# A change to a kernel

A Trainium2 kernel in Tile. Each change is traced through the code before it is run; then its result is given, and at the end why.

## The inputs

From the reference program:

~~~python
D_MODEL = 1024
BATCH = 1
SEQ = 512
DEPTH = 1
GRID_W = 64
HEAD_DIM = 64
N_Q_HEADS = 8
N_KV_HEADS = 2
Q_PER_KV = N_Q_HEADS // N_KV_HEADS
ATTN_WIDTH = N_Q_HEADS * HEAD_DIM
KV_WIDTH = N_KV_HEADS * HEAD_DIM
Q_BLOCK = 128
ROPE_THETA = 10000.0
AXIAL_DIM = HEAD_DIM // 2
SSD_D_INNER = D_MODEL
SSD_HEADDIM = 64
SSD_HEADS = SSD_D_INNER // SSD_HEADDIM
SSD_GROUPS = 2
SSD_HEADS_PER_GROUP = SSD_HEADS // SSD_GROUPS
SSD_STATE = 128
CONV_K = 5
CHUNK = 128
CONV_CH = SSD_D_INNER + 2 * SSD_GROUPS * SSD_STATE
N_BRANCH = 2
D_FF = ((8 * D_MODEL // 3 + 255) // 256) * 256
EPS = 1e-6
IN_SPLITS = (ATTN_WIDTH, KV_WIDTH, KV_WIDTH, SSD_D_INNER, CONV_CH, 2 * SSD_HEADS, N_BRANCH * D_MODEL)
D_IN_PROJ = sum(IN_SPLITS)
kernel_name = "hybrid_gqa_ssd_gated_sandwich_block"
_drawn_inputs = setup_inputs
def setup_inputs(seed: int = 0) -> dict:
    key = jax.random.key(seed)
    ks = jax.random.split(key, 24)
    L = DEPTH
    nrm = lambda k, shape, fan_in: jax.random.normal(k, shape, jnp.float32) * fan_in ** -0.5
    gain = lambda k, shape: 1.0 + 0.05 * jax.random.normal(k, shape, jnp.float32)
    dt0 = jnp.exp(jax.random.uniform(ks[6], (2, L, SSD_HEADS), jnp.float32, math.log(1e-3), math.log(1e-1)))
    dt_bias = dt0 + jnp.log(-jnp.expm1(-dt0))
    a_log = jnp.log(jax.random.uniform(ks[7], (2, L, SSD_HEADS), jnp.float32, 1.0, 16.0))
    return {
        "x": jax.random.normal(ks[0], (BATCH, SEQ, D_MODEL), jnp.float32),
        "w_in": nrm(ks[1], (L, D_MODEL, D_IN_PROJ), D_MODEL),
        "q_norm": gain(ks[2], (L, HEAD_DIM)),
        "k_norm": gain(ks[3], (L, HEAD_DIM)),
        "conv_w": nrm(ks[4], (L, CONV_K, CONV_CH), CONV_K),
        "conv_b": 0.02 * jax.random.normal(ks[5], (L, CONV_CH), jnp.float32),
        "dt_bias_f": dt_bias[0],
        "dt_bias_b": dt_bias[1],
        "a_log_f": a_log[0],
        "a_log_b": a_log[1],
        "d_skip": 1.0 + 0.1 * jax.random.normal(ks[8], (L, SSD_HEADS), jnp.float32),
        "ssd_norm": gain(ks[9], (L, SSD_D_INNER)),
        "w_attn_proj": nrm(ks[10], (L, ATTN_WIDTH, D_MODEL), ATTN_WIDTH),
        "w_ssd_proj": nrm(ks[11], (L, SSD_D_INNER, D_MODEL), SSD_D_INNER),
        "w_out": nrm(ks[12], (L, D_MODEL, D_MODEL), D_MODEL),
        "norm1_pre": gain(ks[13], (L, D_MODEL)),
        "norm1_post": gain(ks[14], (L, D_MODEL)),
        "norm2_pre": gain(ks[15], (L, D_MODEL)),
        "norm2_post": gain(ks[16], (L, D_MODEL)),
        "w_gate_up": nrm(ks[17], (L, D_MODEL, 2 * D_FF), D_MODEL),
        "w_down": nrm(ks[18], (L, D_FF, D_MODEL), D_FF),
    }
def setup_inputs(seed=0):
    import zlib
    import numpy as np
    out = dict(_drawn_inputs(seed))
    spreads = {}
    factors = {'q_norm': 8.0, 'k_norm': 8.0, 'conv_b': 2.845}
    for name, (base, spread) in spreads.items():
        noise = np.random.default_rng([zlib.crc32(name.encode()), seed]).standard_normal(out[name].shape)
        drawn = base * np.exp(spread * noise) if base else spread * noise
        out[name] = __import__('jax').numpy.asarray(drawn.astype(out[name].dtype))
    for name, factor in factors.items():
        out[name] = (out[name] * factor).astype(out[name].dtype)
    return out
~~~

## The kernel

This version passes the check below. Parts that the changes do not touch are left out, as marked.

~~~python
import numpy as np
from contextlib import ExitStack
from itertools import chain
import concourse.bass as bass
import concourse.tile as tile
from concourse import mybir
F32 = mybir.dt.float32
F32R = mybir.dt.float32r
BF16 = mybir.dt.bfloat16
I32 = mybir.dt.int32
U32 = mybir.dt.uint32
AF = mybir.ActivationFunctionType
ALU = mybir.AluOpType
AX = mybir.AxisListType
PSUM = bass.MemoryType.PSUM
DRAM = bass.MemoryType.DRAM
P = 128
D = 1024
S = 512
NT = S // P
KD = D // P
HD = 64
NQ = 8
NKV = 2
DFF = 2816
NF = DFF // P
EPS = 1e-6
NG = 2
XBH = 4
KVH = (0, 1, 3)
RBK = (5, 2)
RK = 5
XAT = (0, 0, 2, 4, 6, 8, 8, 8, 8)
EARLY = 2
PIN = 9
WARM = 9
AHEAD = 2
C_TRIF, C_TRIB, C_ID, C_DEL, C_END = 0, 128, 256, 384, 392
R_DTB, R_AL, R_D, R_QK, R_END = 0, 32, 64, 80, 336
BLOCKS = ("A11", "A12", "A22", "R1", "R2", "R3", "R4")
class Halves:
    def __init__(self, tiles):
        self.tiles = tiles
    def __getitem__(self, at):
        p, c = at
        i = c.start // 512
        return self.tiles[i][p, c.start - 512 * i : c.stop - 512 * i]
class Block:
    def __init__(self, ctx, tc, a, out):
        self.tc, self.nc, self.a, self.out = tc, tc.nc, a, out
        self.V, self.A, self.G, self.T = tc.nc.vector, tc.nc.scalar, tc.nc.gpsimd, tc.nc.tensor
        pool = lambda name, bufs, **kw: ctx.enter_context(tc.tile_pool(name=name, bufs=bufs, **kw))
        self.cp = pool("cp", 1)
        self.tp = pool("tp", 6)
        self.wp = pool("wp", 3)
        self.mp = pool("mp", 1)
        self.early = ExitStack()
        self.bp = self.early.enter_context(tc.tile_pool(name="bp", bufs=4))
        self.sp = self.early.enter_context(tc.tile_pool(name="sp", bufs=1))
        self.pp = pool("pp", 2, space=PSUM)
        self.dp = pool("dp", 1, space=DRAM)
        self.n = 0
        self.wseq, self.wraw, self.wready = self.weights(), [], []
    def nm(self, s):
        self.n += 1
        return f"{s}_{self.n}"
    SLOTS = {"x": 14, "z": 8, "q": 15, "t": 17, "e": 25}
    def slot(self, tag, shape, dt=F32, name="s"):
        pool = self.mp if tag == "t" else self.sp
        return pool.tile([P] + list(shape), dt, tag=tag, name=self.nm(name), bufs=self.SLOTS[tag])
    def const(self, shape, dt=F32, name="c"):
        n = self.nm(name)
        return self.cp.tile(list(shape), dt, tag=n, name=n)
    def tiny(self, n, name="t", dt=F32):
        return self.tp.tile([P, 16], dt, tag=name, name=self.nm(name))[:, :n]
    def ps(self, tag):
        return self.pp.tile([P, 512], F32, tag=tag, name=self.nm(tag))
    def load(self, dst, src):
        self.nc.sync.dma_start(dst, src)
    def weights(self):
        a = self.a
        for k0, kn in ((0, 3), (3, 3), (6, 2)):
            yield a["w_kv"][:, k0 : k0 + kn, :], kn * 288, "v" if k0 == 0 else "g"
        for j in range(12):
            yield a["w_xbc"][j], 1024, "g"
        for n in range(2):
            for i in range(4):
                yield a["w_z"][n, i], 1024, "g"
        for j in range(2 * KD):
            yield a["w_g"][j], 1024, "g"
        for j in range(KD):
# ... lines 92 to 96 left out
    def wload(self):
        c = next(self.wseq, None)
        if c is not None:
            src, n, lo = c
            raw = self.wp.tile([P, 1024], F32, tag="raw", name=self.nm("raw"))
            self.load(raw[:, :n], src)
            self.wraw.append((raw, n, lo))
    def wnext(self):
        while len(self.wready) <= AHEAD and self.presplit():
            pass
        return self.wready.pop(0)
    def presplit(self):
        if not self.wraw:
            self.wload()
        if not self.wraw:
            return False
        raw, n, lo = self.wraw.pop(0)
        e = self.V if lo == "v" else self.G
        h, l = (self.wp.tile([P, 1024], F32R, tag=s, name=self.nm(s), bufs=4) for s in ("whi", "wlo"))
        self.A.copy(h[:, :n], raw[:, :n])
        e.tensor_tensor(l[:, :n], raw[:, :n], h[:, :n].bitcast(F32), ALU.subtract)
        self.wready.append((h, l))
        return True
    def square_sum(self, dst, src, scale=1.0):
        j = self.tp.tile([P, 512], BF16, tag="junk", name=self.nm("junk"), bufs=1)
        self.A.activation(j, src, AF.Square, scale=scale, accum_out=dst)
    def row_rstd(self, ss, dst, sqrt=False):
        V = self.V
        s2 = ss.rearrange("p (t i) -> p t i", i=2)
        v = self.tiny(NT, "rv")
        V.tensor_tensor(v, s2[:, :, 0], s2[:, :, 1], ALU.add)
        V.tensor_scalar(v, v, 1.0 / D, EPS, ALU.mult, ALU.add)
        V.tensor_copy(dst, self.rsqrt(v, NT, sqrt))
        diag = self.slot("t", [NT, P], name="diag")
        for t in range(NT):
            V.tensor_scalar(diag[:, t], self.ident, dst[:, t : t + 1], None, ALU.mult)
        return diag.rearrange("p t s -> p (t s)")
    def spread(self, diag, bank, tag):
        p = self.ps(bank)
        self.T.matmul(p, self.ones, diag, start=True, stop=True)
        row = self.slot(tag, [S], name="row")
        self.A.copy(row, p)
        return row
    def mm3(self, o, lh, ll, rh, rl, first, last):
        self.T.matmul(o, ll, rh, start=first, stop=False)
        self.T.matmul(o, lh, rl, start=False, stop=False)
        self.T.matmul(o, lh, rh, start=False, stop=last)
    def hilo(self, hi, lo, src):
        self.last_hi = self.A.copy(hi, src)
        self.V.tensor_tensor(lo, src, hi.bitcast(F32), ALU.subtract)
    def rsqrt(self, v, n, sqrt=False):
        V = self.V
        nv, y, t = (self.tiny(n, s) for s in ("rn", "ry", "rt"))
        V.tensor_scalar(nv, v, -0.5, None, ALU.mult)
        if sqrt:
            self.last_sqrt = self.A.activation(t, v, AF.Sqrt)
            V.reciprocal(y, t)
        return self.newton(v, nv, y, t, 1 if sqrt else 3)
    def newton(self, v, nv, y, t, steps):
        V = self.V
        if steps > 1:
            yi = y.bitcast(I32)
            V.tensor_scalar(yi, v.bitcast(I32), 1, None, ALU.arith_shift_right)
            V.tensor_scalar(yi, yi, -1, 0x5F3759DF, ALU.mult, ALU.add)
        for _ in range(steps):
            if v.shape[-1] == 1:
                V.tensor_scalar(t, y, y, nv, ALU.mult, ALU.mult)
            else:
                V.tensor_tensor(t, y, y, ALU.mult)
                V.tensor_tensor(t, t, nv, ALU.mult)
            V.scalar_tensor_tensor(y, t, 1.5, y, ALU.add, ALU.mult)
        return y
    def rms_cols(self, halves, sqrt=False, scale=1.0):
        V, A = self.V, self.A
        ss = self.tiny(2, "ss")
        for i, h in enumerate(halves):
            self.square_sum(ss[:, i : i + 1], h, scale)
            if i == 0:
                V.tensor_scalar(ss[:, 0:1], ss[:, 0:1], 1.0 / D, EPS, ALU.mult, ALU.add)
        v = self.tiny(1, "rv")
        V.tensor_scalar(v, ss[:, 1:2], 1.0 / D, ss[:, 0:1], ALU.mult, ALU.add)
        return self.rsqrt(v, 1, sqrt)
    def gain(self, name, tag):
        g = []
        for i in range(2):
            t = self.slot(tag, [512], name="gn")
            self.load(t, self.a[name][i * 512 : i * 512 + 512].partition_broadcast(P))
            g.append(t)
        return g
    def setup(self):
        V, A, G, T, a = self.V, self.A, self.G, self.T, self.a
# ... lines 188 to 190 left out
        raws = [self.wp.tile([P, 1024], F32, tag="raw", name=self.nm("raw")) for _ in range(3)]
        raws.append(Halves([self.slot("q", [512], name="raw") for _ in range(2)]))
        wh, wl = ([self.wp.tile([P, 1024], F32R, tag=n, name=self.nm(n), bufs=4) for _ in range(4)] for n in ("whi", "wlo"))
        gcol = self.const([P, KD], name="gcol")
        self.cst = cst = self.const([P, C_END], name="cst")
        self.ident = cst[:, C_ID : C_ID + P]
        half = lambda w, k: w[k // 2][:, k % 2 * 512 : k % 2 * 512 + 512]
        for k in range(KD):
            xT.append(self.slot("t", [S], name="xT"))
            self.load(xT[k], a["xT"][k * P : k * P + P])
            if k == 0:
                self.load(gcol, a["norm1_pre"])
            self.load(half(raws, k), a["w_q"][k // 2, :, k % 2 * 512 : k % 2 * 512 + 512])
            if k == 4:
                self.load(self.ident, a["cst"][:, C_ID : C_ID + P])
            for t, i in xs[XAT[k] : XAT[k + 1]]:
                self.load(x[t][i], a["x"][t * P : t * P + P, i * 512 : i * 512 + 512])
        for _ in range(3):
            self.wload()
        self.ones = self.const([P, P], name="ones")
        self.rstd = self.const([P, NT], name="rstd")
        ss = self.tiny(2 * NT, "ss")
        engines = {getattr(mybir.EngineType, n) for n in ("PE", "Activation", "DVE", "Pool")}
        with self.tc.manual_schedule(engines=engines):
            V.memset(self.ones, 1.0)
            A.activation(self.tiny(1, "rt"), self.ones[:, 0:1], AF.Sqrt)
            warm = self.ps("sa")
            for _ in range(WARM):
                T.matmul(warm[:, :P], self.ones, self.ones, start=True, stop=True)
            pq = [self.ps(("sc", "mm")[t % 2]) for t in range(NT)]
            for k in range(KD):
                xh.append(self.slot("q", [S], F32R, "xh"))
                xl.append(self.slot("x", [S], F32R, "xl"))
                A.mul(xh[k], xT[k], gcol[:, k : k + 1])
# ... lines 225 to 231 left out
            rb = self.ps("sa")
# ... lines 233 to 238 left out
        self.hT = [[self.bp.tile([P, 4, S], F32R, tag="b8", name=self.nm("hT")) for _ in range(2)] for _ in range(2)]
        q = [self.slot("t", [512], name="q") for _ in range(NT)]
        rbs = self.slot("t", [S], name="rbs")
        first = A.copy(rbs, rb)
# ... lines 243 to 269 left out
        return q
    def hk(self, T2, k, sl=slice(0, S)):
        return T2[0][k // 4][:, k % 4, sl], T2[1][k // 4][:, k % 4, sl]
    def rope_tables(self):
        V = self.V
# ... lines 275 to 280 left out
        for j, sc in ((0, HD ** -0.5), (1, 1.0)):
# ... lines 282 to 284 left out
        self.kT = [[self.slot("q", [S], F32R, "kT") for _ in range(2)] for _ in range(NKV)]
    def head_squares(self, src, i):
        sq = self.slot("t", [512], name="sq")
        self.A.activation(sq, src, AF.Square)
        self.V.tensor_reduce(self.hr[0][:, 8 * i : 8 * i + 8], self.hv(sq), AX.X, ALU.add)
    def head_rstd(self):
        ss, nv, y, t = self.hr
        self.V.tensor_scalar(ss, ss, 1.0 / HD, EPS, ALU.mult, ALU.add)
        self.V.tensor_scalar(nv, ss, -0.5, None, ALU.mult)
        self.newton(ss, nv, y, t, 3)
        self.hr = y
    def head_rope(self, src, cos, sin, nh, r):
        V = self.V
        n = nh * HD
        h3 = lambda z: z.rearrange("p (h d) -> p h d", h=nh)
        v5 = lambda z: z.rearrange("p (h e b d) -> p h e b d", h=nh, e=2, b=2)
        b1, b2 = self.slot("t", [n], name="b1"), self.slot("t", [n], name="b2")
        V.tensor_tensor(h3(b1), h3(src), cos, ALU.mult)
        for b in range(2):
            self.G.tensor_tensor(v5(b2)[:, :, :, b], v5(src)[:, :, :, 1 - b], sin(b), ALU.mult)
        V.tensor_tensor(b1, b1, b2, ALU.add)
        V.tensor_tensor(h3(b1), h3(b1), r.unsqueeze(2).to_broadcast([P, nh, HD]), ALU.mult)
        return h3(b1)
    def trr(self, dst, src):
        self.T.transpose(dst.bitcast(F32R), src, self.identr)
    def qrope(self, qs):
        V, A = self.V, self.A
# ... lines 312 to 322 left out
    def q_transposed(self, sts):
        V, A = self.V, self.A
        for h in range(NQ):
            p = self.ps("sb")
            for t in range(NT):
                self.trr(p[:, t * P : t * P + P], sts[t][h // 4][:, h % 4].rearrange("p e d -> p (e d)"))
            qT = self.slot("q", [S], F32R, "qT")
            (A.copy if h % 2 else V.tensor_copy)(qT, p)
            self.qT.append(qT)
    def kvproj(self):
        V, A, T, a = self.V, self.A, self.T, self.a
# ... lines 334 to 342 left out
        pks = [self.ps(tag) for tag in ("sb", "sb", "sa", "sa")]
# ... lines 344 to 354 left out
    def krope(self, kk):
        V, A = self.V, self.A
# ... lines 357 to 363 left out
        for half in range(2):
# ... lines 365 to 370 left out
    def k_transposed(self, sts):
        V, A = self.V, self.A
        for half in range(2):
            for e in range(2):
                p = self.ps("sb")
                for i in range(4):
                    self.trr(p[:, i * P : i * P + P], sts[half][e][:, i].rearrange("p e d -> p (e d)"))
                p4 = p.rearrange("p (t g s) -> p t g s", t=2, g=2)
                for g in range(NKV):
                    dst = self.kT[g][e][:, half * 256 : half * 256 + 256].rearrange("p (t s) -> p t s", t=2)
                    (A.copy if g else V.tensor_copy)(dst, p4[:, :, g])
    def decays(self):
        V, A, T = self.V, self.A, self.T
        new = lambda name: self.const([P, NT, 32], name=name)
        packs = []
        def tmp(name):
            i = len(packs) % 4
            if i == 0:
                packs.append(self.slot("t", [4, NT, 32], name="dk"))
            else:
                packs.append(packs[-1])
            return packs[-1][:, i]
# ... lines 393 to 396 left out
        A.activation(u, ax, AF.Exp, scale=-1.0)
# ... lines 398 to 414 left out
        p = self.ps("sc")
        af, ab = (z.rearrange("p (c h) -> p c h", c=NT) for z in (tmp("ab").rearrange("p c h -> p (c h)")[:, i : i + 64] for i in (0, 64)))
# ... lines 417 to 439 left out
        for st, src, j, o in ((stl, v, 2, 0), (str_, fg, 0, 2)):
# ... lines 441 to 447 left out
            p = self.ps("sc")
# ... lines 449 to 451 left out
    def xbc(self):
        V, A, T, a = self.V, self.A, self.T, self.a
# ... lines 454 to 457 left out
        for j in range(12):
            wh, wl = self.wnext()
            p = self.ps(("mm", "sc")[j // 2 % 2])
# ... lines 461 to 478 left out
            else:
                self.CT.append(u)
    def x_transposed(self, half, us):
        for c in range(NT):
            p = self.ps("sa")
            for i, u in enumerate(us):
                self.T.transpose(p[:, i * P : i * P + P], u[:, c * P : c * P + P], self.ident)
            (self.A.copy if c % 2 else self.V.tensor_copy)(self.xs[c][half], p)
    def b_transposed(self, u):
        p = self.ps("sa")
        for c in range(NT):
            self.T.transpose(p[:, c * P : c * P + P], u[:, c * P : c * P + P], self.ident)
        b = self.slot("x", [NT, P], name="Bt")
        self.A.copy(b, p.rearrange("p (c n) -> p c n", c=NT))
        self.Bt.append(b)
    def chan_major(self, p, wh, wl, hT, sl=slice(0, S), ks=range(KD), first=True, last=True):
        ks = list(ks)
        for k in ks:
            hh, hl = self.hk(hT, k, sl)
            c = slice(k * P, k * P + P)
            self.mm3(p[:, sl], wh[:, c], wl[:, c], hh, hl, first and k == ks[0], last and k == ks[-1])
# ... lines 500 to 504 left out
                p = self.ps("mm")
# ... lines 506 to 514 left out
    def softmax_rows(self, h):
        V, A, T = self.V, self.A, self.T
# ... lines 517 to 519 left out
            ps = self.ps("sa")
# ... lines 521 to 533 left out
    def transpose_probs(self, prs):
        pt = []
        for k in range(NT):
            pp = self.ps("sb")
            for t in range(NT):
                self.T.transpose(pp[:, t * P : t * P + P], prs[t][:, k * P : k * P + P], self.ident)
            d = self.slot("t", [S], name="pt")
            (self.A.copy if k % 2 else self.V.tensor_copy)(d, pp)
            pt.append(d)
        return pt
# ... lines 544 to 553 left out
                po = self.ps("sc")
# ... lines 555 to 563 left out
    def attn_proj(self):
        self.at = []
        for j in range(KD):
            wh, wl = self.wnext()
            p = self.ps("mm")
            for k in range(4):
                c = slice(k * P, k * P + P)
                self.mm3(p, wh[:, c], wl[:, c], *self.aT[k], k == 0, k == 3)
            at = self.slot("t", [S], name="at")
            self.A.copy(at, p)
            self.at.append(at)
    def spill(self, p):
        st = self.tp.tile([P, S], F32, tag="spill", name=self.nm("spill"), bufs=2)
        self.A.copy(st, p)
        n = self.nm("spd")
        d = self.dp.tile([P, S], F32, tag=n, name=n)
        self.load(d, st)
        return d
    def gates(self, js):
        for j in js:
            wh, wl = self.wnext()
            p = self.ps("mm")
            self.chan_major(p, wh, wl, self.hT)
            self.g_d[j] = self.spill(p)
            yield 5.2
    @staticmethod
    def hv(t):
        return t.rearrange("p (h d) -> p h d", h=8)
    def bch(self, t, c, d, g):
        return t[:, c, d * 16 + g * 8 : d * 16 + g * 8 + 8].unsqueeze(2).to_broadcast([P, 8, HD])
    def step(self, H, c, d, g):
        xw = self.slot("t", [512], name="xw")
        self.V.tensor_tensor(self.hv(xw), self.hv(self.xs[c][g]), self.bch(self.wst, c, d, g), ALU.mult)
        p = self.ps("sb")
        self.T.matmul(p, self.Bt[g][:, c], xw, start=True, stop=True)
        n = self.slot("t", [512], name="H")
        if H is None:
            self.A.copy(n, p)
        else:
            self.G.tensor_tensor(self.hv(n), self.hv(H), self.bch(self.dec, c, d, g), ALU.mult)
            self.V.tensor_tensor(n, n, p, ALU.add)
        return n
    def ssd_pre(self, c, g):
        V, A, T = self.V, self.A, self.T
        cc = slice(c * P, c * P + P)
        pcb = self.ps("sb")
        T.matmul(pcb[:, :P], self.BT[g][:, cc], self.CT[g][:, cc], start=True, stop=True)
        cb = self.slot("t", [2, P], name="cb")
        A.copy(cb[:, 0], pcb[:, :P])
        V.tensor_tensor(cb[:, 1], cb[:, 0], self.ident, ALU.mult)
        cd = self.tiny(1, "cd")
        V.tensor_reduce(cd, cb[:, 1], AX.X, ALU.add)
# ... lines 616 to 619 left out
    def ssd_decay(self, c, g, b, cb):
        V, A, T = self.V, self.A, self.T
# ... lines 622 to 626 left out
        r = self.R[c, b]
        pf, pb = self.ps("sa"), self.ps("sa")
        for p, d in ((pf, 0), (pb, 1)):
            rr = slice(d * 64 + g * 32, d * 64 + g * 32 + 32)
            T.matmul(p, self.lT[rr, c], r[rr], start=True, stop=True)
        E = self.slot("t", [4, P], name="E")
        pf4 = pf.rearrange("p (h l) -> p h l", h=4)
# ... lines 634 to 637 left out
    def ssd_combine(self, c, g, yd, dcol, H):
        V, G, T = self.V, self.G, self.T
        y = self.slot("q", [512], name="y")
        G.tensor_tensor(self.hv(y), self.hv(self.xs[c][g]), dcol.unsqueeze(2).to_broadcast([P, 8, HD]), ALU.mult)
        for d in range(2):
            if H[d] is None:
                continue
            po = self.ps("sb")
            T.matmul(po, self.CT[g][:, c * P : c * P + P], H[d], start=True, stop=True)
            t1 = self.slot("q", [512], name="t1")
            V.tensor_tensor(self.hv(t1), self.hv(po), self.bch(self.ecs, c, d, g), ALU.mult)
# ... lines 649 to 652 left out
    def ssd(self):
        V, T = self.V, self.T
        self.R = {}
        self.zss = self.const([P, 2 * NT], name="zss")
        hb = [[None, None] for _ in range(NT)]
        for c in range(NT - 1, 0, -1):
            for g in range(2):
                hb[c - 1][g] = self.step(hb[c][g], c, 1, g)
                yield 0.9
        hf = [None, None]
        units = [(c, g, b) for c in range(NT) for g in range(2) for b in range(2)]
        pre, E = {}, {}
        def ahead(i):
            if i < len(units):
                c, g, b = units[i]
                if b == 0:
                    pre[c, g] = self.ssd_pre(c, g)
                E[i] = self.ssd_decay(c, g, b, pre[c, g][0])
        ahead(0)
        for i, (c, g, b) in enumerate(units):
            ahead(i + 1)
            if b == 0:
                yd = self.ps("sc")
            for j in range(4):
                h = 4 * b + j
                T.matmul(yd[:, h * HD : h * HD + HD], E[i][:, j], self.xs[c][g][:, h * HD : h * HD + HD], start=True, stop=True)
            yield 1.6
            if b == 1:
# ... lines 681 to 688 left out
    def ssd_transposed(self):
        self.yT = [[self.bp.tile([P, 4, S], F32R, tag="b8", name=self.nm("yT")) for _ in range(2)] for _ in range(2)]
        for k in range(KD):
            p = self.ps(("sa", "sb")[k // 2 % 2])
            for c in range(NT):
                self.T.transpose(p[:, c * P : c * P + P], self.z[c][k // 4][:, (k % 4) * P : (k % 4) * P + P], self.ident)
            hi, lo = self.hk(self.yT, k)
            g = self.gssd[:, k : k + 1]
            self.A.mul(hi, p, g)
            self.V.scalar_tensor_tensor(lo, p, g, hi.bitcast(F32), ALU.mult, ALU.subtract)
    def y_rstd(self):
        diag = self.row_rstd(self.zss, self.rstd)
        self.ry = self.spread(diag, "sb", "t")
    def mix(self):
        V, A, G = self.V, self.A, self.G
        self.mT = []
        for j in range(KD):
            wh, wl = self.wnext()
            p = self.ps(("mm", "sc")[j % 2])
            self.chan_major(p, wh, wl, self.yT)
            ga, gs = (self.slot("q", [S], name=n) for n in ("ga", "gs"))
            at = self.at[j]
            for dst, src in ((ga, self.g_d[j]), (gs, self.g_d[KD + j])):
                self.load(dst, src)
            A.activation(ga, ga, AF.Sigmoid)
            A.activation(gs, gs, AF.Sigmoid)
# ... lines 715 to 717 left out
            V.tensor_tensor(gs, gs, at, ALU.add)
            hi, lo = self.slot("t", [S], F32R, "mTh"), self.slot("t", [S], F32R, "mTl")
            self.hilo(hi, lo, gs)
            self.mT.append((hi, lo))
    def banks8(self):
        return [[self.ps(tag) for _ in range(2)] for tag in ("sa", "sb", "mm", "sc")]
    def token_major8(self, nk, ntail, lhs, epilogue):
        po = self.banks8()
        w = []
        def one(k, t, n):
            hh, hl = lhs(k)
            wh, wl = w[k]
            tok, c = slice(t * P, t * P + P), slice(n * 512, n * 512 + 512)
            self.mm3(po[t][n], hh[:, tok], hl[:, tok], wh[:, c], wl[:, c], k == 0, k == nk - 1)
        for k in range(nk):
            w.append(self.wnext())
            if k < nk - ntail:
                for t in range(NT):
                    for n in range(2):
                        one(k, t, n)
        rest = None
        for t in range(NT):
            for n in range(2):
                for k in range(nk - ntail, nk):
                    one(k, t, n)
            if rest:
                rest()
            rest = epilogue(t, po[t])
        return rest
    def out_proj(self):
        V, A, G, T = self.V, self.A, self.G, self.T
        self.blk = {n: [self.sp.tile([P, 4, 256], F32R, tag="A", name=self.nm(n), bufs=14) for _ in range(2)] for n in BLOCKS}
        g1, g2 = self.gain("norm1_post", "e"), self.gain("norm2_pre", "e")
        self.x2_d = []
        self.xss = self.const([P, 2 * NT], name="xss")
        plain = {}
        def part(name, t, src, lo):
            hi, l = (b[:, :, t % 2 * P : t % 2 * P + P] for b in self.blk[name])
            s4 = src.rearrange("p (k s) -> p k s", k=4)
            A.copy(hi, s4)
            lo.tensor_tensor(l, s4, hi.bitcast(F32), ALU.subtract)
        def blocks(m, t):
            p = []
            for i in range(2):
                p.append(self.ps(("sa", "sb", "mm", "sc")[t]))
                for k in range(4):
                    T.transpose(p[i][:, k * P : k * P + P], m[i][:, k * P : k * P + P], self.ident)
            if t < 2:
                for i in range(2):
                    part(("A11", "A12")[i], t, p[i], V)
                    f = self.slot("e", [512], name="af")
                    A.copy(f, p[i])
                    plain[t, i] = f
                return
            a11, a12 = plain[t - 2, 0], plain[t - 2, 1]
            r = {n: self.slot("e", [512], name=n) for n in ("R1", "R2", "R3", "R4")}
            V.tensor_tensor(r["R3"], a11, p[0], ALU.subtract)
            part("R3", t, r["R3"], G)
            V.tensor_copy(r["R2"], p[0])
            V.tensor_tensor(r["R1"], p[1], r["R2"], ALU.subtract)
            V.scalar_tensor_tensor(r["R2"], r["R1"], -1.0, a11, ALU.mult, ALU.subtract)
            V.scalar_tensor_tensor(r["R4"], r["R2"], -1.0, a12, ALU.mult, ALU.subtract)
            part("R4", t, r["R4"], V)
            part("R2", t, r["R2"], G)
            part("A22", t, p[1], V)
            part("R1", t, r["R1"], G)
        def epilogue(t, po):
            x = [self.slot("e", [512], name="xr") for _ in range(2)]
            for i in range(2):
                self.load(x[i], self.a["x"][t * P : t * P + P, i * 512 : i * 512 + 512])
            m = [self.slot("e", [512], name="m") for _ in range(2)]
            r = self.rms_cols(po, sqrt=True)
            for i in range(2):
                V.tensor_tensor(m[i], po[i], g1[i], ALU.mult)
            for i in range(2):
                V.scalar_tensor_tensor(x[i], m[i], r, x[i], ALU.mult, ALU.add)
            n = self.nm("x2d")
            d = self.dp.tile([P, D], F32, tag=n, name=n)
            for i in range(2):
                self.load(d[:, i * 512 : i * 512 + 512], x[i])
            self.x2_d.append(d)
            for i in range(2):
                V.tensor_tensor(m[i], x[i], g2[i], ALU.mult)
            for i in range(2):
                self.square_sum(self.xss[:, 2 * t + i : 2 * t + i + 1], x[i])
            return lambda: blocks(m, t) if t != 2 else late.append((m, t))
        late = []
        rest = self.token_major8(KD, 4, lambda k: self.mT[k], epilogue)
        return (lambda: blocks(*late[0])), rest
    def product(self, dst, w, a, start):
        ah, al = self.blk[a]
        for k in range(4):
            c = slice(k * P, k * P + P)
            for i, (x, y) in enumerate(((w[1][:, c], ah), (w[0][:, c], al), (w[0][:, c], ah))):
                self.T.matmul(dst, x, y[:, k], start=start and k == 0 and i == 0, stop=k == 3 and i == 2, skip_group_check=True)
    def ffn(self, blocks2, blocks3):
        V, A, G = self.V, self.A, self.G
        self.act = []
        def prepare(j):
            raw = [self.wp.tile([P, 1024], F32, tag="raw", name=self.nm("raw")) for _ in range(2)]
            for i in range(2):
                self.load(raw[i], self.a["w_gu"][j, i])
            b11, b12, b22, b21 = raw[0][:, :512], raw[0][:, 512:], raw[1][:, :512], raw[1][:, 512:]
            w = {}
            def split(src, dst, lo):
                A.copy(dst[0], src)
                lo.tensor_tensor(dst[1], src, dst[0].bitcast(F32), ALU.subtract)
            w["B11"] = [self.slot("e", [512], F32R, "b11") for _ in range(2)]
            wide = [[self.wp.tile([P, 1024], F32R, tag=s, name=self.nm(s), bufs=4) for s in ("whi", "wlo")] for _ in range(3)]
            for n, (i, c) in {"B22": (0, 0), "B21": (0, 1), "P1": (1, 0), "P3": (1, 1), "P2": (2, 0), "P4": (2, 1)}.items():
                w[n] = [t[:, c * 512 : c * 512 + 512] for t in wide[i]]
            p = {n: self.slot("e", [512], name=n) for n in ("P1", "P2", "P3", "P4")}
            G.tensor_tensor(p["P3"], b12, b22, ALU.add)
            G.tensor_tensor(p["P1"], b11, b12, ALU.add)
            split(raw[1], wide[0], V)
            split(b11, w["B11"], V)
            V.tensor_tensor(p["P2"], p["P1"], b22, ALU.add)
            V.tensor_tensor(p["P4"], p["P2"], b21, ALU.add)
            for n in ("P3", "P2", "P4", "P1"):
                split(p[n], w[n], V)
            return w
        rb = None
        ready, late = [], None
        def finish(j, w, u, x7, pw, g):
            self.product(u[:, :256], w["P1"], "R1", False)
            up = self.slot("e", [512], name="up")
            A.copy(up[:, :256], pw[:, :256])
            V.tensor_tensor(up[:, :256], up[:, :256], u[:, :256], ALU.add)
            V.tensor_tensor(up[:, 256:], x7, u[:, :256], ALU.add)
            V.tensor_tensor(g, g, rb, ALU.mult)
            A.activation(g, g, AF.Silu)
            act = self.slot("t" if j < self.SLOTS["t"] else "e", [S], name="act")
            V.scalar_tensor_tensor(act, up, -1.0, g, ALU.mult, ALU.mult)
            self.act.append(act)
        first = []
        for j in range(2):
            w = prepare(j)
            v, u = self.ps("sb"), self.ps("sa")
            self.product(v[:, :256], w["B21"], "A12", True)
            if j == 0:
                blocks2()
            self.product(u[:, :256], w["B11"], "A11", True)
            first.append((w, v, u))
        blocks3()
        rb = self.spread(self.row_rstd(self.xss, self.rstd, sqrt=True), "mm", "e")
        for j in range(NF):
            if j < 2:
                w, v, u = first[j]
            else:
                w = prepare(j)
                v, u = self.ps("sb"), self.ps("sa")
                self.product(v[:, :256], w["B21"], "A12", True)
                self.product(u[:, :256], w["B11"], "A11", True)
            if late:
                finish(*late)
            g = self.slot("e", [512], name="g")
            A.copy(g[:, :256], v[:, :256])
            V.tensor_tensor(g[:, :256], g[:, :256], u[:, :256], ALU.add)
            px, pw = self.ps("sc"), self.ps("mm")
            self.product(px[:, :256], w["P3"], "R3", True)
            x7 = self.slot("e", [256], name="x7")
            A.copy(x7, px[:, :256])
            self.product(pw[:, :256], w["B22"], "R4", True)
            self.product(u[:, :256], w["P2"], "R2", False)
            self.product(px[:, :256], w["P4"], "A22", False)
            A.copy(g[:, 256:], px[:, :256])
            V.tensor_tensor(g[:, 256:], g[:, 256:], u[:, :256], ALU.add)
            late = (j, w, u, x7, pw, g)
        finish(*late)
    def down(self):
        V, A = self.V, self.A
        g = self.gain("norm2_post", "e")
        self.wseq = ((self.a["w_dn"][j], 1024, "v") for j in range(NF))
        split = {}
        def lhs(k):
            for i in range(k // 2 * 2, min(k // 2 * 2 + 4, NF), 2):
                if i not in split:
                    split[i] = hi, lo = [self.sp.tile([P, 2, S], F32R, tag="A", name=self.nm(n), bufs=14) for n in ("ach", "acl")]
                    for e in range(2):
                        A.copy(hi[:, e], self.act[i + e])
                        V.tensor_tensor(lo[:, e], self.act[i + e], hi[:, e].bitcast(F32), ALU.subtract)
            return [h[:, k % 2] for h in split[k // 2 * 2]]
        def epilogue(t, po):
            x = [self.slot("e", [512], name="x2") for _ in range(2)]
            for i in range(2):
                self.load(x[i], self.x2_d[t][:, i * 512 : i * 512 + 512])
            m = [self.slot("e", [512], name="o") for _ in range(2)]
            r2 = self.rstd[:, t : t + 1]
            r = self.rms_cols(po, sqrt=True, scale=r2)
            V.tensor_tensor(r, r, r2, ALU.mult)
            for i in range(2):
                V.tensor_tensor(m[i], po[i], g[i], ALU.mult)
            for i in range(2):
                V.scalar_tensor_tensor(m[i], m[i], r, x[i], ALU.mult, ALU.add)
                self.load(self.out[t * P : t * P + P, i * 512 : i * 512 + 512], m[i])
        self.token_major8(NF, 4, lhs, epilogue)
    @staticmethod
    def weave(main, main_us, fill, fill_us):
        done = at = 0.0
        for us in main:
            at += us
            while done / fill_us < at / main_us:
                n = next(fill, None)
                if n is None:
                    break
                done += n
        for _ in fill:
            pass
    def run(self):
# ... lines 927 to 929 left out
        self.xbc()
        with self.tc.issue_after(self.tap[PIN].ins):
            ks = self.krope(kk)
            qs = self.qrope(qs)
        self.g_d = [None] * (2 * KD)
        fill = chain(self.zproj(), self.gates(range(NG)))
        self.k_transposed(ks)
        for _ in range(EARLY):
# ... lines 938 to 940 left out
        self.weave(self.attention(), 46.0, fill, 5.2 * (8 + NG - EARLY))
        with self.tc.issue_after(self.last_exp.ins):
            for z in self.z:
                for i in range(2):
                    self.A.activation(z[i], z[i], AF.Silu)
        self.weave(self.ssd(), 41.0, self.gates(range(NG, 2 * KD)), 5.2 * (2 * KD - NG))
        self.ssd_transposed()
# ... lines 948 to 951 left out
        with self.tc.tile_pool(name="lp", bufs=1, reuse_waits="tile") as self.sp:
            self.feed_forward()
    def feed_forward(self):
        with self.tc.manual_schedule(engines={mybir.EngineType.PE}):
            self.ffn(*self.out_proj())
        self.down()
def shape_constants():
    i = np.arange(P)
    c = np.zeros((P, C_END), np.float32)
    c[:, C_TRIF : C_TRIF + P] = i[:, None] <= i[None, :]
    c[:, C_TRIB : C_TRIB + P] = i[:, None] >= i[None, :]
    c[:, C_ID : C_ID + P] = i[:, None] == i[None, :]
    c[:, C_DEL : C_DEL + 8] = ((i[:, None] % 64) // 4) % 8 == np.arange(8)[None, :]
    return c
def rope_tables():
    f = np.float32
    half = HD // 2
    inv = f(10000.0) ** (-np.arange(0, half, 2, dtype=f) / f(half))
    tok = np.arange(S)
    ang = [(tok // 64).astype(f)[:, None] * inv[None], (tok % 64).astype(f)[:, None] * inv[None]]
    cos = np.concatenate([np.cos(ang[0])] * 2 + [np.cos(ang[1])] * 2, 1)
    sin = np.concatenate([-np.sin(ang[0]), np.sin(ang[0]), -np.sin(ang[1]), np.sin(ang[1])], 1)
    lay = lambda tab: tab.reshape(NT, P, HD).transpose(1, 0, 2)
    return np.stack([lay(cos), lay(sin)], 1).astype(f)
def lay_out(inputs):
    g = {n: np.asarray(v)[0] for n, v in inputs.items()}
    w = g["w_in"]
    q, kv, z, xbc, dt, gt = (w[:, s] for s in (slice(0, 512), slice(512, 768), slice(768, 1792), slice(1792, 3328),
                                               slice(3328, 3360), slice(3360, 5408)))
    def rows(m, n, kk):
        K, N = m.shape
        return m.reshape(K // (P * kk), kk, P, N // n, n).transpose(3, 0, 2, 1, 4).reshape(N // n, K // (P * kk), P, kk * n)
    def pairs(m):
        gt, up = m[:NF], m[NF:]
        first, second = np.concatenate([gt[..., :512], up[..., :512]], 2), np.concatenate([up[..., 512:], gt[..., 512:]], 2)
        return np.stack([first, second], 1)
    swap = np.arange(HD).reshape(2, 2, 16)[:, ::-1].reshape(HD)
    r = [g["dt_bias_f"], g["dt_bias_b"], g["a_log_f"], g["a_log_b"], g["d_skip"],
         g["q_norm"], g["q_norm"][swap], g["k_norm"], g["k_norm"][swap]]
    conv = np.concatenate([g["conv_w"], g["conv_b"][None]], 0)
    o = {
        "x": g["x"],
# ... lines 994 to 1005 left out
        "w_gu": pairs(rows(g["w_gate_up"], P, KD)[:, 0]),
        "w_dn": g["w_down"].reshape(NF, P, D),
    }
    o["xT"] = g["x"].T
    for n in ("norm1_pre", "ssd_norm"):
        o[n] = g[n].reshape(KD, P).T
    for n in ("norm1_post", "norm2_pre", "norm2_post"):
        o[n] = g[n]
    return {n: np.ascontiguousarray(v) for n, v in o.items()}
def kernel(**inputs):
    import concourse.bacc as bacc
# ... lines 1017 to 1019 left out
    for n, v in lay_out(inputs).items():
        arrays[f"in_{n}"] = v
        a[n] = nc.dram_tensor(f"in_{n}", v.shape, mybir.dt.from_np(v.dtype), kind="ExternalInput").ap()
    out = nc.dram_tensor("out_0", (S, D), F32, kind="ExternalOutput").ap()
    with tile.TileContext(nc) as tc, ExitStack() as ctx:
        Block(ctx, tc, a, out).run()
    r = run_bass_kernel_spmd(nc, [arrays], core_ids=[0])
    return r.results[0]["out_0"].reshape(1, S, D)
~~~

## The check

Each version is built for the chip and then run in the instruction-level simulator with its race detector on. The run must end, and the outputs must be finite and agree with the reference within bounds. A version can fail by a data race, a semaphore race, a deadlock, NaN or inf, wrong values, a read of memory that it has not written, or a refusal by the build. The simulator fills memory that was never written with NaN and refuses most reads of bytes that still belong to an earlier tile. Tile gives a tile its slot at its first write; tiles of one tag take their slots in the order in which the code first writes them, while other ready work may be reordered; a deadlock over slots is found when the kernel is built.

## Change 1, to the kernel above

~~~diff
--- before.py
+++ after.py
@@ -37,7 +37,7 @@
 AHEAD = 2
 C_TRIF, C_TRIB, C_ID, C_DEL, C_END = 0, 128, 256, 384, 392
 R_DTB, R_AL, R_D, R_QK, R_END = 0, 32, 64, 80, 336
-BLOCKS = ("A11", "A12", "A22", "R1", "R2", "R3", "R4")
+NPLAIN = 3
 class Halves:
     def __init__(self, tiles):
         self.tiles = tiles
@@ -64,7 +64,7 @@
     def nm(self, s):
         self.n += 1
         return f"{s}_{self.n}"
-    SLOTS = {"x": 14, "z": 8, "q": 15, "t": 17, "e": 25}
+    SLOTS = {"x": 14, "z": 8, "q": 15, "t": 17, "e": 21}
     def slot(self, tag, shape, dt=F32, name="s"):
         pool = self.mp if tag == "t" else self.sp
         return pool.tile([P] + list(shape), dt, tag=tag, name=self.nm(name), bufs=self.SLOTS[tag])
@@ -746,41 +746,42 @@
         return rest
     def out_proj(self):
         V, A, G, T = self.V, self.A, self.G, self.T
-        self.blk = {n: [self.sp.tile([P, 4, 256], F32R, tag="A", name=self.nm(n), bufs=14) for _ in range(2)] for n in BLOCKS}
+        self.h2T = [[self.sp.tile([P, 4, S], F32R, tag="h", name=self.nm("h2T"), bufs=4) for _ in range(2)] for _ in range(2)]
+        half = lambda i, t: [x[i][:, :, t * 256 : t * 256 + 256] for x in self.h2T]
+        self.blk = {"A11": half(0, 0), "A12": half(1, 0), "A22": half(1, 1)}
+        for n in ("R1", "R2", "R3", "R4"):
+            self.blk[n] = [self.sp.tile([P, 4, 256], F32R, tag="R", name=self.nm(n), bufs=8) for _ in range(2)]
         g1, g2 = self.gain("norm1_post", "e"), self.gain("norm2_pre", "e")
         self.x2_d = []
         self.xss = self.const([P, 2 * NT], name="xss")
         plain = {}
-        def part(name, t, src, lo):
-            hi, l = (b[:, :, t % 2 * P : t % 2 * P + P] for b in self.blk[name])
-            s4 = src.rearrange("p (k s) -> p k s", k=4)
-            A.copy(hi, s4)
-            lo.tensor_tensor(l, s4, hi.bitcast(F32), ALU.subtract)
         def blocks(m, t):
-            p = []
-            for i in range(2):
-                p.append(self.ps(("sa", "sb", "mm", "sc")[t]))
+            ps = [self.ps(("sa", "sb", "mm", "sc")[t]) for _ in range(2)]
+            for i, p in enumerate(ps):
                 for k in range(4):
-                    T.transpose(p[i][:, k * P : k * P + P], m[i][:, k * P : k * P + P], self.ident)
-            if t < 2:
-                for i in range(2):
-                    part(("A11", "A12")[i], t, p[i], V)
-                    f = self.slot("e", [512], name="af")
-                    A.copy(f, p[i])
-                    plain[t, i] = f
-                return
-            a11, a12 = plain[t - 2, 0], plain[t - 2, 1]
-            r = {n: self.slot("e", [512], name=n) for n in ("R1", "R2", "R3", "R4")}
-            V.tensor_tensor(r["R3"], a11, p[0], ALU.subtract)
-            part("R3", t, r["R3"], G)
-            V.tensor_copy(r["R2"], p[0])
-            V.tensor_tensor(r["R1"], p[1], r["R2"], ALU.subtract)
+                    T.transpose(p[:, k * P : k * P + P], m[i][:, k * P : k * P + P], self.ident)
+                p4 = p.rearrange("p (k s) -> p k s", k=4)
+                self.hilo(self.h2T[0][i][:, :, t * P : t * P + P], self.h2T[1][i][:, :, t * P : t * P + P], p4)
+            for i, p in enumerate(ps):
+                if t < 2:
+                    plain[t, i] = self.slot("e", [512], name="af")
+                    A.copy(plain[t, i], p)
+                else:
+                    plain[t, i] = p
+        def combine(t):
+            a11, a12, a21, a22 = plain[t - 2, 0], plain[t - 2, 1], plain[t, 0], plain[t, 1]
+            r = {n: self.slot("e", [512], name=n) for n in ("R3", "R2", "R1")}
+            V.tensor_tensor(r["R3"], a11, a21, ALU.subtract)
+            A.copy(r["R2"], a21)
+            V.tensor_tensor(r["R1"], a22, r["R2"], ALU.subtract)
             V.scalar_tensor_tensor(r["R2"], r["R1"], -1.0, a11, ALU.mult, ALU.subtract)
-            V.scalar_tensor_tensor(r["R4"], r["R2"], -1.0, a12, ALU.mult, ALU.subtract)
-            part("R4", t, r["R4"], V)
-            part("R2", t, r["R2"], G)
-            part("A22", t, p[1], V)
-            part("R1", t, r["R1"], G)
+            r["R4"] = a12
+            V.scalar_tensor_tensor(a12, r["R2"], -1.0, a12, ALU.mult, ALU.subtract)
+            for n, lo in (("R3", G), ("R4", V), ("R2", G), ("R1", V)):
+                hi, l = (b[:, :, t % 2 * P : t % 2 * P + P] for b in self.blk[n])
+                s4 = r[n].rearrange("p (k s) -> p k s", k=4)
+                A.copy(hi, s4)
+                lo.tensor_tensor(l, s4, hi.bitcast(F32), ALU.subtract)
         def epilogue(t, po):
             x = [self.slot("e", [512], name="xr") for _ in range(2)]
             for i in range(2):
@@ -803,20 +804,38 @@
             return lambda: blocks(m, t) if t != 2 else late.append((m, t))
         late = []
         rest = self.token_major8(KD, 4, lambda k: self.mT[k], epilogue)
-        return (lambda: blocks(*late[0])), rest
+        return (lambda: blocks(*late[0])), rest, combine
     def product(self, dst, w, a, start):
         ah, al = self.blk[a]
         for k in range(4):
             c = slice(k * P, k * P + P)
             for i, (x, y) in enumerate(((w[1][:, c], ah), (w[0][:, c], al), (w[0][:, c], ah))):
                 self.T.matmul(dst, x, y[:, k], start=start and k == 0 and i == 0, stop=k == 3 and i == 2, skip_group_check=True)
-    def ffn(self, blocks2, blocks3):
+    def ffn(self, blocks2, blocks3, combine):
         V, A, G = self.V, self.A, self.G
         self.act = []
+        def raws(j):
+            raw = [self.wp.tile([P, 1024], F32, tag="raw", name=self.nm("raw")) for _ in range(2)]
+            for i in range(2):
+                self.load(raw[i], self.a["w_gu"][j, i])
+            return raw
+        def prepare_plain(j):
+            w = {}
+            raw = raws(j)
+            for n, (i, c) in {"B11": (0, 0), "B12": (0, 1), "B21": (1, 1), "B22": (1, 0)}.items():
+                w[n] = hi, lo = [self.slot("t", [512], F32R, s) for s in ("ph", "pl")]
+                A.copy(hi, raw[i][:, c * 512 : c * 512 + 512])
+                V.tensor_tensor(lo, raw[i][:, c * 512 : c * 512 + 512], hi.bitcast(F32), ALU.subtract)
+            return w
+        def plainly(p, w, u, sl):
+            for i in range(2):
+                wh, wl = w[f"B{i + 1}{u + 1}"]
+                for k in range(4):
+                    c = slice(k * P, k * P + P)
+                    self.mm3(p[:, sl], wh[:, c], wl[:, c], self.h2T[0][i][:, k, sl], self.h2T[1][i][:, k, sl],
+                             i == 0 and k == 0, i == 1 and k == 3)
         def prepare(j):
-            raw = [self.wp.tile([P, 1024], F32, tag="raw", name=self.nm("raw")) for _ in range(2)]
-            for i in range(2):
-                self.load(raw[i], self.a["w_gu"][j, i])
+            raw = raws(j)
             b11, b12, b22, b21 = raw[0][:, :512], raw[0][:, 512:], raw[1][:, :512], raw[1][:, 512:]
             w = {}
             def split(src, dst, lo):
@@ -836,38 +855,56 @@
             for n in ("P3", "P2", "P4", "P1"):
                 split(p[n], w[n], V)
             return w
-        rb = None
-        ready, late = [], None
+        rb = late = None
+        def activate(j, up, sign, g):
+            V.tensor_tensor(g, g, rb, ALU.mult)
+            A.activation(g, g, AF.Silu)
+            act = self.slot("t" if j < self.SLOTS["t"] else "e", [S], name="act")
+            V.scalar_tensor_tensor(act, up, sign, g, ALU.mult, ALU.mult)
+            self.act.append(act)
         def finish(j, w, u, x7, pw, g):
             self.product(u[:, :256], w["P1"], "R1", False)
             up = self.slot("e", [512], name="up")
             A.copy(up[:, :256], pw[:, :256])
             V.tensor_tensor(up[:, :256], up[:, :256], u[:, :256], ALU.add)
             V.tensor_tensor(up[:, 256:], x7, u[:, :256], ALU.add)
-            V.tensor_tensor(g, g, rb, ALU.mult)
+            activate(j, up, -1.0, g)
+        first, whole = [], slice(0, S)
+        for j in range(2):
+            w = prepare_plain(j)
+            ps = [self.ps("sa" if j == 0 else "sb") for _ in range(2)]
+            for u in range(2):
+                plainly(ps[u], w, u, slice(0, 256))
+            first.append((w, ps))
+            (blocks2, blocks3)[j]()
+        last_hi = self.last_hi
+        for w, ps in first:
+            for u in range(2):
+                plainly(ps[u], w, u, slice(256, S))
+        rb = self.spread(self.row_rstd(self.xss, self.rstd, sqrt=True), "mm", "e")
+        for t in (2, 3):
+            combine(t)
+        for j in range(NPLAIN):
+            if j < 2:
+                w, ps = first[j]
+            else:
+                with self.tc.issue_after(last_hi.ins):
+                    w = prepare_plain(j)
+                ps = [self.ps("sa") for _ in range(2)]
+                for u in range(2):
+                    plainly(ps[u], w, u, whole)
+            g = self.slot("e", [512], name="g")
+            V.tensor_tensor(g, ps[0], rb, ALU.mult)
             A.activation(g, g, AF.Silu)
-            act = self.slot("t" if j < self.SLOTS["t"] else "e", [S], name="act")
-            V.scalar_tensor_tensor(act, up, -1.0, g, ALU.mult, ALU.mult)
+            act = self.slot("t", [S], name="act")
+            V.tensor_tensor(act, g, ps[1], ALU.mult)
             self.act.append(act)
-        first = []
-        for j in range(2):
-            w = prepare(j)
+        for j in range(NPLAIN, NF):
+            with self.tc.issue_after(last_hi.ins):
+                w = prepare(j)
             v, u = self.ps("sb"), self.ps("sa")
             self.product(v[:, :256], w["B21"], "A12", True)
-            if j == 0:
-                blocks2()
             self.product(u[:, :256], w["B11"], "A11", True)
-            first.append((w, v, u))
-        blocks3()
-        rb = self.spread(self.row_rstd(self.xss, self.rstd, sqrt=True), "mm", "e")
-        for j in range(NF):
-            if j < 2:
-                w, v, u = first[j]
-            else:
-                w = prepare(j)
-                v, u = self.ps("sb"), self.ps("sa")
-                self.product(v[:, :256], w["B21"], "A12", True)
-                self.product(u[:, :256], w["B11"], "A11", True)
             if late:
                 finish(*late)
             g = self.slot("e", [512], name="g")
@@ -892,7 +929,7 @@
         def lhs(k):
             for i in range(k // 2 * 2, min(k // 2 * 2 + 4, NF), 2):
                 if i not in split:
-                    split[i] = hi, lo = [self.sp.tile([P, 2, S], F32R, tag="A", name=self.nm(n), bufs=14) for n in ("ach", "acl")]
+                    split[i] = hi, lo = [self.sp.tile([P, 2, S], F32R, tag="R", name=self.nm(n), bufs=8) for n in ("ach", "acl")]
                     for e in range(2):
                         A.copy(hi[:, e], self.act[i + e])
                         V.tensor_tensor(lo[:, e], self.act[i + e], hi[:, e].bitcast(F32), ALU.subtract)
~~~

### Trace

1. The diff, in order.
   - `BLOCKS` goes and `NPLAIN = 3` comes. `SLOTS["e"]` goes from 25 to 21.
   - `out_proj`: tag `"A"` (14 tiles) becomes tag `"h"` (4 tiles `[P,4,512]`) and tag `"R"` (8 tiles `[P,4,256]`). A11, A12 and A22 become slices of `h2T`.
   - `part` goes. `blocks` now writes `h2T` through `hilo` and stores `plain[t,i]`: an `"e"` tile for t<2, the PSUM tile itself for t>=2.
   - A new `combine(t)` builds R1 to R4 later, and `out_proj` also returns it.
   - `ffn`: adds `raws`, `prepare_plain` (8 `"t"` tiles per trip), `plainly` and `activate`. A new prologue handles j=0 and 1, then runs `spread(..., "mm", "e")`, then `combine(2)` and `combine(3)`. A plain loop covers j<3 and the old loop covers j=3..21.
   - `down`: `ach`/`acl` move to tag `"R"`, 8 slots.

2. Space per partition.
   - Old: A 14 × 4096 = 57344 bytes, e 25 × 2048 = 51200, sum 108544.
   - New: h 4 × 8192 = 32768, R 8 × 4096 = 32768, e 21 × 2048 = 43008, sum 108544.
   - The sum is unchanged, so space closes.

3. Indices of the blocks.
   - `half(i, t)` takes `x[i][:, :, t*256 : t*256+256]` from the hi list and the lo list, which gives a (hi, lo) pair as `product` unpacks it.
   - A11 is features 0..511, tokens 0..255. A12 is features 512..1023, same tokens. A22 is features 512.., tokens 256...
   - `hilo` writes tokens t*128.. for i=0,1, so t=0,1 fill A11 and A12, and t=3 completes A22. Writers precede readers in the code.

4. Weights and sign.
   - `pairs` lays out raw 0 as gate[:512], up[:512] and raw 1 as up[512:], gate[512:].
   - `prepare_plain` maps B11 (0,0), B12 (0,1), B21 (1,1), B22 (1,0). With u=0, `plainly` uses B11 and B21, the gate. With u=1 it uses B12 and B22, up. Both are right.
   - The plain path multiplies g by `ps[1]` without -1. The old `up` is a negated sum and still gets sign -1.0.

5. Do the two halves of a plain bank destroy each other?
   - Columns 0..255 finish with i==1, k==3, stop. Columns 256..511 later begin with start=True in the same bank.
   - The Trainium skill's PSUM page says that flag clears written-bits over the bank but not data. The first half receives no further accumulation, so its values stand.

6. Operands of `combine`.
   - R3 reads a11 (SBUF) and a21 (PSUM). R1 reads a22 (PSUM) and R2 (SBUF). The `scalar_tensor_tensor` calls of R2 and R4 read SBUF only. At most one tensor input is in PSUM.
   - GpSimd's `lo` subtracts read `r[n]` in SBUF. The in-place write of a12 is elementwise over the same range.
   - The algebra: R1 = a22-a21, R2 = a21-a22-a11, R4 = a11+a22-a21-a12, as before.

7. `"t"` slots (17).
   - `mT` holds 16, the last 8 of them until the PE's out_proj matmuls end. Then come 8 tiles for j=0, 8 for j=1 and `diag`: 17 exactly.
   - act0 needs a slot from plain j=0, freed by its second-half matmuls, which stand before `spread` on the PE. Trip j=2 holds act0, act1, 8 plain tiles and act2: 11. The last t act is j=16, 17 acts in all. This closes.

8. PSUM banks in PE order. `pp` has 2 slots for each of sa, sb, mm, sc.
   - `banks8` takes all eight. blocks(0) reuses sa and blocks(1) reuses sb.
   - Plain j=0 takes sa, blocks2 takes mm, plain j=1 takes sb, blocks3 takes sc.
   - sa and sb are freed by the copies of blocks(0) and blocks(1), and mm and sc by epilogues 2 and 3. All of these can proceed.
   - After blocks2, `plain[t, i] = p` keeps both mm tiles: plain[2,0] and plain[2,1]. After blocks3 both sc tiles are kept.

9. The next user of mm is `rb = self.spread(self.row_rstd(...), "mm", "e")`.
   - It runs `p = self.ps("mm")` and `self.T.matmul(p, self.ones, diag, ...)`. Both mm slots are held, so the matmul must wait for the release of plain[2,0].
   - The readers of plain[2,0] after `hilo` are in `combine(2)`: `V.tensor_tensor(r["R3"], a11, a21, ALU.subtract)` and `A.copy(r["R2"], a21)`.
   - The call `for t in (2, 3): combine(t)` stands below `spread`. Vector and Scalar are outside the PE's manual schedule. Could their work be moved ahead of the spread matmul to free the bank?

10. Test of that move against tag `"e"`.
    - `spread` makes `row = self.slot(tag, [S])` with tag `"e"` and first writes it by `self.A.copy(row, p)`.
    - `combine(2)` makes R3, R2 and R1 by `self.slot("e", ...)`, first written afterwards in the code.
    - Tiles of one tag are first written in code order, so R3 and R2 cannot be first written before `row`, even if `"e"` slots are free.

11. The resulting cycle.
    - `A.copy(row, p)` waits for the spread matmul.
    - The spread matmul waits for an mm slot, so for the release of plain[2,0].
    - That release waits for the writes of R3 and R2 in `combine(2)`.
    - Those writes wait for the first write of `row` in tag `"e"`.
    - Plain[2,1] gives no way out: after `hilo` it is read only by R1's subtract, also an `"e"` first write and itself dependent on R2.

12. Is the cycle escaped by any earlier copy?
    - In `blocks`, only t<2 gets an SBUF copy. The t>=2 branch is `plain[t, i] = p`.
    - In the old code the equivalent reads of the mm banks sat inside `blocks(m, 2)`, before `spread`, so the banks were free by then. The change moved these reads behind a tile that needs the bank. No printed line breaks the cycle.

13. Remaining places.
    - `"R"`: R1 to R4 × 2 = 8 tiles. In `down`, `lhs` makes 2 tiles per pair of k and looks one pair ahead, so live tiles stay well below 8 once the R blocks are done.
    - `last_hi` is the last `hilo` copy of blocks3, recorded before use. `late` is None at j=3, so `if late` skips.
    - None of these adds a fault.

14. Weighing. Values, flags, operand placement and space all close. The slot cycle between PSUM tag `"mm"` and SBUF tag `"e"` around `spread` and `combine(2)` does not depend on timing, because both orders are fixed. The forecast is a deadlock over slots, found when the kernel is built.

Verdict before the run: it deadlocks (chance of passing: 5 in 100).

### Result

The version deadlocked.

~~~text
DeadlockException: Deadlock detected!
Tile raw_1100_4722 (needed by I-4724, InstDMACopy from kernel.py::79) is waiting for a slot of tag 'raw' of pool 'wp' (bufs=3); all of that tag's slots are held by raw_1085_4646, raw_1086_4647, raw_1099_4721.
Tile mm_1073_4600 (needed by I-4601, InstMatmult from kernel.py::136) is waiting for a slot of tag 'mm' of pool 'pp' (bufs=2); all of that tag's slots are held by mm_1052_4388, mm_1053_4389.
If the tiles on a line above must be live at the same time, raise bufs= for their tag or give some of them another tag.
  line 1061, in kernel: with tile.TileContext(nc) as tc, ExitStack() as ctx:
~~~

## Trying a fix

Steps 9 to 11 of the trace found this. mm_1073_4600 is the bank of `spread`; mm_1052_4388 and mm_1053_4389 are plain[2,0] and plain[2,1]. raw_1100_4722 (trip 3) queues behind it, through the `"t"` tiles of trip 2. Both `combine` calls must precede `spread`.

~~~diff
--- before.py
+++ after.py
@@ -882,7 +882,7 @@
             for u in range(2):
                 plainly(ps[u], w, u, slice(256, S))
-        rb = self.spread(self.row_rstd(self.xss, self.rstd, sqrt=True), "mm", "e")
         for t in (2, 3):
             combine(t)
+        rb = self.spread(self.row_rstd(self.xss, self.rstd, sqrt=True), "mm", "e")
         for j in range(NPLAIN):
             if j < 2:
~~~

`combine` issues nothing on the PE and needs no `rb`, so its reads can now free both mm banks before the spread matmul. Its six `"e"` tiles plus four `af` tiles and `row` make 11 of 21 slots, and space is unchanged. Later trips need about 15 `"e"` slots with five late acts, and `"R"` holds its eight tiles until `down`. The risk left is a second slot cycle or a value fault that the build stop hid. Chance of passing: 86 in 100.

The patched version passed the check.

The run confirms the order as the cure; the patched version was not run on a chip. The cause's "Both `combine` calls must precede `spread`" is too strong: `combine(2)` alone reads the two mm banks, and `combine(3)` reads sc. Moving both puts `row` behind three more `"e"` tiles than the cycle requires. The rest of the change stays, and no other printed place shows the same slip.

## Why change 1 failed

The rule that decides the case is the stated one that tiles of one tag are first written in code order; a free `"e"` slot does not lift it. The message names only slots held, so the `"e"` link comes from the code and that rule. Before the change, the reads of the t=2 banks, and the `"e"` tiles they fill, stood in `blocks`, ahead of `spread`.

On a chip. The build stops while the instructions are being ordered, so no program exists and nothing reaches a chip.

The trace in hindsight. Steps 9 to 11 decided it. The message confirms the bank side, and the patched version, differing only in the order of `spread` and `combine`, supports the rest. Recounted: 57344 + 51200 and 32768 + 32768 + 43008 both give 108544, and 16 + 1 fills the 17 `"t"` slots. The trace did not foresee the `"raw"` line, a follow-on. The patched version also settles the doubts on space and tag `"R"` in the build, and on signs and the shared written-bits in the simulator, where all passed.

To carry over. When a change defers the reads of a PSUM tile past another request for the same tag, check that those reads can run first, including whether their outputs share a tag with a tile that the code first writes before them and that can be filled only after the waiting instruction has run.
